# A change to a kernel

A Trainium2 kernel in raw Bass. Each change is traced through the code before it is run; then its result is given, and at the end why.

## The inputs

From the reference program:

~~~python
D_MODEL = 2048
BATCH = 1
SEQ = 256
DEPTH = 1
BRANCH_WIDTH = 1024
N_BRANCHES = 3
BLOCK_Q = 128
NORM_EPS = 1e-6
DA_HEADS = 8
DA_HEAD_DIM = 64
DA_V_DIM = 2 * DA_HEAD_DIM
ML_HEADS = 4
ML_QK_DIM = 128
ML_V_DIM = 256
ML_CONV = 4
ML_CHUNK = 64
ML_QK_WIDTH = 2 * ML_HEADS * ML_QK_DIM
DSA_HEADS = 8
DSA_LATENT = 256
DSA_V_DIM = 128
IDX_HEADS = 16
IDX_DIM = 64
IDX_TOPK_MAX = 256
IN_SPLITS = (
    DA_HEADS * 2 * DA_HEAD_DIM,
    DA_HEADS * 2 * DA_HEAD_DIM,
    DA_HEADS * DA_V_DIM,
    BRANCH_WIDTH,
    ML_QK_WIDTH,
    ML_HEADS * ML_V_DIM,
    2 * ML_HEADS,
    BRANCH_WIDTH,
    BRANCH_WIDTH,
    DSA_HEADS * DSA_LATENT,
    DSA_LATENT,
    IDX_HEADS * IDX_DIM,
    IDX_DIM,
    IDX_HEADS,
    BRANCH_WIDTH,
    N_BRANCHES * D_MODEL,
)
N_IN = sum(IN_SPLITS)
kernel_name = "hybrid_diffattn_mlstm_dsa_gated"
_drawn_inputs = setup_inputs
def setup_inputs(seed: int = 0) -> dict:
    key = jax.random.key(seed)
    ks = jax.random.split(key, 16)
    nrm = jax.random.normal
    f32 = jnp.float32
    x = nrm(ks[0], (BATCH, SEQ, D_MODEL), f32)
    pre_norm_g = 1.0 + 0.02 * nrm(ks[1], (DEPTH, D_MODEL), f32)
    w_in = nrm(ks[2], (DEPTH, D_MODEL, N_IN), f32) * (D_MODEL ** -0.5)
    da_lambda = 0.1 * nrm(ks[3], (DEPTH, 4, DA_HEAD_DIM), f32)
    da_norm_g = 1.0 + 0.02 * nrm(ks[4], (DEPTH, DA_V_DIM), f32)
    ml_conv_w = nrm(ks[5], (DEPTH, ML_CONV, ML_QK_WIDTH), f32) * (ML_CONV ** -0.5)
    ml_conv_b = 0.02 * nrm(ks[6], (DEPTH, ML_QK_WIDTH), f32)
    base = jnp.stack([jnp.zeros((ML_HEADS,), f32), jnp.linspace(3.0, 6.0, ML_HEADS, dtype=f32)])
    ml_gate_b = base[None] + 0.1 * nrm(ks[7], (DEPTH, 2, ML_HEADS), f32)
    ml_norm_g = 1.0 + 0.02 * nrm(ks[8], (DEPTH, ML_V_DIM), f32)
    dsa_kv_norm_g = 1.0 + 0.02 * nrm(ks[9], (DEPTH, DSA_LATENT), f32)
    dsa_ik_norm_g = 1.0 + 0.02 * nrm(ks[10], (DEPTH, IDX_DIM), f32)
    dsa_w_uv = nrm(ks[11], (DEPTH, DSA_HEADS, DSA_LATENT, DSA_V_DIM), f32) * (DSA_LATENT ** -0.5)
    w_branch = nrm(ks[12], (DEPTH, N_BRANCHES, BRANCH_WIDTH, D_MODEL), f32) * (BRANCH_WIDTH ** -0.5)
    w_out = nrm(ks[13], (DEPTH, D_MODEL, D_MODEL), f32) * (D_MODEL ** -0.5)
    post_norm_g = 1.0 + 0.02 * nrm(ks[14], (DEPTH, D_MODEL), f32)
    return {"x": x, "pre_norm_g": pre_norm_g, "w_in": w_in, "da_lambda": da_lambda,
            "da_norm_g": da_norm_g, "ml_conv_w": ml_conv_w, "ml_conv_b": ml_conv_b,
            "ml_gate_b": ml_gate_b, "ml_norm_g": ml_norm_g, "dsa_kv_norm_g": dsa_kv_norm_g,
            "dsa_ik_norm_g": dsa_ik_norm_g, "dsa_w_uv": dsa_w_uv, "w_branch": w_branch,
            "w_out": w_out, "post_norm_g": post_norm_g}
def setup_inputs(seed=0):
    import zlib
    import numpy as np
    out = dict(_drawn_inputs(seed))
    spreads = {}
    factors = {'da_lambda': 8.0,
     'da_norm_g': 4.81,
     'ml_conv_b': 8.0,
     'ml_norm_g': 7.666,
     'dsa_kv_norm_g': 8.0,
     'dsa_ik_norm_g': 3.815,
     'post_norm_g': 3.942}
    for name, (base, spread) in spreads.items():
        noise = np.random.default_rng([zlib.crc32(name.encode()), seed]).standard_normal(out[name].shape)
        drawn = base * np.exp(spread * noise) if base else spread * noise
        out[name] = __import__('jax').numpy.asarray(drawn.astype(out[name].dtype))
    for name, factor in factors.items():
        out[name] = (out[name] * factor).astype(out[name].dtype)
    return out
~~~

## The kernel

This version passes the check below. Parts that the changes do not touch are left out, as marked.

~~~python
import math
from contextlib import ExitStack
import concourse.bass as bass
from concourse import mybir
F32 = mybir.dt.float32
F32R = mybir.dt.float32r
ALU = mybir.AluOpType
ACT = mybir.ActivationFunctionType
AX = mybir.AxisListType
P = 128
D_MODEL = 2048
SEQ = 256
TILES = SEQ // P
# ... lines 14 to 16 left out
BRANCHES = 3
# ... lines 18 to 37 left out
GROUP = 512
UNIT_KT = 2
RING = 4
AHEAD = 4
FULL_UNITS = KT // UNIT_KT
# ... lines 43 to 53 left out
class Part:
    def __init__(self, unit0, group0, turns, units, groups):
        self.unit0, self.group0, self.turns, self.units, self.groups = unit0, group0, turns, units, groups
    def unit(self, i, k):
        return i * self.units + (self.unit0 + k)
    def group(self, i, k):
        return i * self.groups + (self.group0 + k)
    def next(self, turns, units, groups):
        return Part(self.unit0 + self.turns * self.units, self.group0 + self.turns * self.groups,
                    turns, units, groups)
PA0 = Part(0, 0, 1, 2 * FULL_UNITS, 2)
PS = PA0.next(1, FULL_UNITS, 1)
# ... lines 66 to 68 left out
PC = PB.next(4, 2 * FULL_UNITS, 2)
PAIR_UNITS = FULL_UNITS + HALF_UNITS
PP = [PC.next(4, PAIR_UNITS, 2)]
PV = PP[0].next(1, 2, 2)
PP.append(PV.next(4, PAIR_UNITS, 2))
PP.append(PP[1].next(4, PAIR_UNITS, 2))
# ... lines 75 to 80 stand in the diff
    use = (part.unit0 + k) // RING
    small0, small1 = PS.unit0 // RING, PA1.unit0 // RING
    small_uses = min(max(use + 1 - small0, 0), small1 - small0)
    return i * (16 * part.units // RING) + (16 * (use + 1) + 32 * small_uses)
def unit_width(part, k):
    return SMALL if PS.unit0 <= part.unit0 + k < PA1.unit0 else GROUP
class Steps:
    def __init__(self, engine, sem):
        self.engine, self.sem, self.base, self.k, self.per, self.i = engine, sem, 0, 0, 0, 0
# ... lines 90 to 98 left out
def build(nc, x, pre_norm_g, w_in, da_lambda, da_norm_g, ml_conv_w, ml_conv_b, ml_gate_b, ml_norm_g,
          dsa_kv_norm_g, dsa_ik_norm_g, dsa_w_uv, w_branch, w_out, post_norm_g, out):
    with ExitStack() as ctx:
        def sb(name, shape, dt=F32):
            return ctx.enter_context(nc.sbuf_tensor(name, shape, dt))
        def sem(name):
            return ctx.enter_context(nc.semaphore(name))
        xboth = sb("xboth", [P, KT, 2, SEQ], F32R)
        xhi, xlo = xboth[:, :, 0, :], xboth[:, :, 1, :]
        raw = sb("raw", [P, RING, UNIT_KT, GROUP])
        whi = sb("whi", [P, RING, UNIT_KT, GROUP], F32R)
        wlo = sb("wlo", [P, RING, UNIT_KT, GROUP], F32R)
        area0 = sb("area0", [P, TILES, 4096])
# ... lines 112 to 118 left out
        mixed = sb("mixed", [P, TILES, D_MODEL])
        scratch = sb("scratch", [P, 3330])
        small = sb("small", [P, TILES, SMALL])
        ident = sb("ident", [P, P])
# ... lines 123 to 144 left out
        sso, rstdo = tiny[:, 68:76].rearrange("p (t g) -> p t g", t=TILES), tiny[:, 76:78]
# ... lines 146 to 157 left out
        def view(base, at, *shape):
            n = 1
            for s in shape:
                n *= s
            flat = base[:, at:at + n]
            if len(shape) == 2:
                return flat.rearrange("p (a b) -> p a b", a=shape[0])
            if len(shape) == 3:
                return flat.rearrange("p (a b c) -> p a b c", a=shape[0], b=shape[1])
            return flat
# ... lines 168 to 199 left out
        ik_sq = view(area1[:, 1, :], 512, TILES, IDX_DIM)
        ik2 = view(area1[:, 0, :], 512, TILES, 2 * IDX_DIM)
        rows_g = ya_blk[0:KT, 0, 0:P]
        dsa_v = view(area1[:, 0, :], 0, TILES, WIDTH)
        sig = view(area1[:, 1, :], 0, TILES, GROUP)
        prod = view(area1[:, 1, :], 1024, TILES, GROUP)
        room0, room1 = area1[:, 0, 2048:3072], area1[:, 1, 2048:3072]
        iqT = [area0[:, g, 2048:2048 + 4 * SEQ].rearrange("p (j s) -> p j s", j=4) for g in range(2)]
        idx_acc = view(scratch, 2048, 3 * P)
        select = view(scratch, 768, 3 * P)
        idx_relu = view(room1, 0, 2, 3 * P)
        dsa_qT = view(scratch, 2432, 2, SEQ)
        dsa_pT = view(room1, 512, 3 * P)
        dsa_s = view(scratch, 1152, 3 * P)
        dsa_sig = view(scratch, 1536, TILES, P)
# ... lines 215 to 221 stand in the diff
        stream = [[ctx.enter_context(nc.psum_tensor(f"stream{g}{t}", [P, GROUP], F32)) for t in range(TILES)]
                  for g in range(2)]
        M = [ctx.enter_context(nc.psum_tensor(f"mixer{n}", [P, GROUP], F32)) for n in range(4)]
        x_banks = [M[1], M[2], stream[1][0], stream[1][1], M[0], M[1], M[2], M[3]]
        def x_bank(k):
            return {1: M[3], 3: M[0]}.get(k, x_banks[k // 2])
        def out_pair(g):
            return (PP[2].group0 + g) % 2
        iq_group0 = PC.group0 + 2 * IQ_TURN
        iq_banks = [stream[(iq_group0 + j // 2) % 2][j % 2] for j in range(4)]
# ... lines 232 to 236 left out
        raw_landed = [sem(f"raw_landed{n}") for n in range(RING)]
        uv_landed = sem("uv_landed")
        end_landed = sem("end_landed")
        stored = sem("stored")
        whi_ready = sem("whi_ready")
        wlo_ready, pool_split = sem("wlo_ready"), sem("pool_split")
        units_done = sem("units_done")
# ... lines 244 to 272 left out
        gate_tanh, prod_ready, mixed_added, iw_fetched = (sem("gate_tanh"), sem("prod_ready"), sem("mixed_added"),
                                                          sem("iw_fetched"))
        iq_block, iq_taken = sem("iq_block"), sem("iq_taken")
        idx_scores, idx_relu_ready, idx_added = sem("idx_scores"), sem("idx_relu_ready"), sem("idx_added")
        dsa_turned = sem("dsa_turned")
        dsa_qhi_ready, dsa_qlo_ready = sem("dsa_qhi_ready"), sem("dsa_qlo_ready")
        dsa_logits, dsa_negmax, dsa_exp = sem("dsa_logits"), sem("dsa_negmax"), sem("dsa_exp")
# ... lines 280 to 290 stand in the diff
        w_in_d = w_in[0].rearrange("(k p) n -> p k n", p=P)
        w_branch_d = [w_branch[0, b].rearrange("(k p) n -> p k n", p=P) for b in range(BRANCHES)]
        w_out_d = w_out[0].rearrange("(k p) n -> p k n", p=P)
        block = ctx.enter_context(nc.Block())
        @block.sync
        def _(sp):
            def load_group(units, part, i, k0, source, col, ahead=False, waited=False):
                for u in range(units):
                    k = k0 + u
                    slot = (part.unit0 + k) % RING
                    if not (waited and u == 0):
                        sp.wait_ge(wlo_ready, part.unit(i, k) - RING + 1 + (ahead and u == units - 1))
                    sp.dma_start(raw[:, slot, :, :],
                                 source[:, UNIT_KT * u:UNIT_KT * (u + 1), bass.ds(col, GROUP)]
                                 ).then_inc(raw_landed[slot], 16)
            def load_small(u):
                slot = (PS.unit0 + u) % RING
                sp.wait_ge(wlo_ready, PS.unit(0, u) - RING + 1)
                for at, col, n in ((KV0, COL_DSA_KV, DSA_LATENT), (IK0, COL_IK, IDX_DIM + IDX_HEADS),
                                   (IF0, COL_ML_IF, 2 * ML_HEADS)):
                    sp.dma_start(raw[:, slot, :, at:at + n],
                                 w_in_d[:, UNIT_KT * u:UNIT_KT * (u + 1), col:col + n]
                                 ).then_inc(raw_landed[slot], 16)
            def load_x(n):
                part_of_x = slice(X_PIECES[n][0] * X_COLS, X_PIECES[n][1] * X_COLS)
                sp.dma_start(x_sb[:, :, part_of_x], x_d[:, :, part_of_x]).then_inc(x_landed[n], 16)
            def load_first(u, halves=(slice(None),)):
                if u >= RING:
                    sp.wait_ge(wlo_ready, u - RING + 1)
                for j in halves:
                    sp.dma_start(raw[:, u % RING, j, :],
                                 w_in_d[:, UNIT_KT * u:UNIT_KT * (u + 1), COL_A:COL_A + GROUP][:, j, :]
                                 ).then_inc(half_landed[u] if j == 0 else raw_landed[u % RING], 16)
# ... lines 324 to 336 left out
            sp.dma_start(rows[0:32, :], ml_conv_w[0].rearrange("j (b d) -> (j b) d", d=P)).then_inc(rows_landed, 16)
            sp.dma_start(rows[32:40, :], ml_conv_b[0].rearrange("(b d) -> b d", d=P)).then_inc(rows_landed, 16)
            load_group(FULL_UNITS, PA0, 0, FULL_UNITS, w_in_d, COL_A + GROUP)
            for to, of in ((lam_in[:, :, :].rearrange("p a b -> p (a b)"), da_lambda[0].rearrange("a b -> (a b)")),
                           (da_g[:, :], da_norm_g[0]), (ml_g[:, :], ml_norm_g[0]), (kv_g[:, :], dsa_kv_norm_g[0]),
                           (ik_g[:, :], dsa_ik_norm_g[0]), (gate_b[:, :], ml_gate_b[0].rearrange("a b -> (a b)"))):
                sp.dma_start(to, of.partition_broadcast(P)).then_inc(consts_landed, 16)
# ... lines 344 to 350 left out
            for turn0, col in ((0, COL_ML_QKV), (2, COL_ML_OZ)):
                if turn0 == 2:
                    sp.wait_ge(rows_stored, 16)
# ... lines 354 to 366 left out
            for b in range(BRANCHES):
                if b == 1:
                    for g in range(2):
                        slot = (PV.unit0 + g) % RING
                        sp.wait_ge(wlo_ready, PV.unit0 + g - RING + 1)
                        for c in range(2):
                            if c == 1:
                                sp.wait_ge(uv_landed, 16 * (g + 1))
                            sp.dma_start(raw[:, slot, c, :].rearrange("p (h v) -> p h v", v=P),
                                         dsa_w_uv[0, 4 * g:4 * g + 4, c * P:(c + 1) * P].rearrange("h p v -> p h v")
                                         ).then_inc(raw_landed[slot] if c else uv_landed, 16)
                if b == BRANCHES - 1:
                    break
                with sp.Fori(0, PP[b].turns) as i:
                    load_group(FULL_UNITS, PP[b], i, 0, w_in_d, i * GROUP + (COL_GATES + b * D_MODEL), ahead=True)
                    load_group(HALF_UNITS, PP[b], i, FULL_UNITS, w_branch_d[b], i * GROUP, waited=True)
            for i in range(PP[2].turns):
                load_group(FULL_UNITS, PP[2], i, 0, w_in_d, i * GROUP + (COL_GATES + 2 * D_MODEL), ahead=True)
                if i == TILES:
                    sp.dma_start(post_g, post_norm_g[0].partition_broadcast(P)).then_inc(end_landed, 16)
                load_group(HALF_UNITS, PP[2], i, FULL_UNITS, w_branch_d[2], i * GROUP, waited=True)
# ... lines 388 to 399 stand in the diff
        def _(pool):
            steps = Steps(pool, pool_step)
            steps.step(nc.gpsimd.memset(ident[:, :], 0.0))
            nc.gpsimd.affine_select(out=ident[:, :], in_=ident[:, :], compare_op=ALU.not_equal, fill=1.0, base=0,
                                    pattern=[[-1, P]], channel_multiplier=1).then_inc(masks_ready, 1)
# ... lines 405 to 413 left out
            for to, at, n in ((kv_sq, KV0, DSA_LATENT), (ik_sq, IK0, IDX_DIM)):
# ... lines 415 to 420 left out
            with pool.Fori(0, PC.turns) as i:
                pool.wait_ge(units_done, PC.unit(i, 0))
# ... lines 423 to 429 left out
                nc.gpsimd.tensor_copy(guard_h, guard[:, :, bass.ds(i, 1)].rearrange("p t h -> p (t h)")
                                      ).then_inc(ml_fetched, 1)
                pool.wait_ge(ml_exp, i + 1)
                diagonals = ml_E.rearrange("p (c n) -> p c n", n=P)[:, 0:3:2, :]
# ... lines 434 to 439 stand in the diff
            fetch_iw(IW0)
# ... lines 441 to 446 stand in the diff
                pool.wait_ge(whi_ready, part.unit(i, n) + 1)
                nc.gpsimd.tensor_tensor(wlo[:, slot, :, :], raw[:, slot, :, :], whi[:, slot, :, :].bitcast(F32),
                                        ALU.subtract).then_inc(pool_split, 1)
        @block.scalar
        def _(act):
            def round_unit(part, i, k):
                n = k + AHEAD
                slot = (part.unit0 + n) % RING
                width = unit_width(part, n)
                act.wait_ge(raw_landed[slot], landed_count(part, i, n))
                if part.unit0 + n >= RING:
                    act.wait_ge(units_done, part.unit(i, n) - RING + 1)
                nc.scalar.activation(whi[:, slot, :, 0:width], raw[:, slot, :, 0:width], ACT.Copy
                                     ).then_inc(whi_ready, 1)
            def take_group(part, i, k_end, bank_pair, to, width=GROUP):
                act.wait_ge(units_done, part.unit(i, k_end))
                for t in range(TILES):
                    nc.scalar.activation(to[t], stream[bank_pair][t][:, 0:width], ACT.Copy, scale=rstdx[:, t:t + 1]
# ... lines 465 to 467 left out
            nc.scalar.activation(cols[:, 40:56], M[0][:, 0:KT], ACT.Copy).then_inc(cols_ready, 1)
            act.wait_ge(cols_ready, 1)
            def x_high(k):
                nc.scalar.activation(xhi[:, k, :], x_bank(k)[:, (k % 2) * SEQ:(k % 2 + 1) * SEQ], ACT.Copy,
                                     scale=cols[:, 40 + k:41 + k]).then_inc(xhi_ready, 1)
            def round_half(u, j):
                act.wait_ge(raw_landed[u] if j else half_landed[u], 16)
# ... lines 475 to 481 left out
            for j in range(UNIT_KT):
                act.wait_ge(x_turned, UNIT_KT + j + 1)
# ... lines 484 to 535 left out
            nc.scalar.activation(cols[:, 0:40], M[3][:, 0:40], ACT.Copy).then_inc(cols_ready, 1)
            act.wait_ge(row_ready, 2)
            nc.scalar.activation(row_c, row_c, ACT.Exp, scale=-1.0).then_inc(row_act, 1)
# ... lines 539 to 546 left out
            for i in range(PB.turns):
                for s in range(2):
                    h = i * 2 + s
                    for u in range(FULL_UNITS):
# ... lines 551 to 553 left out
                        if u == 1:
                            nc.scalar.activation(da_sig, area0[:, :, bass.ds(h * P + 3 * WIDTH, P)], ACT.Tanh,
                                                 scale=0.5).then_inc(da_tz, 1)
# ... lines 557 to 564 left out
                        if u == 6:
                            act.wait_ge(da_aT_psum, h + 1)
                            nc.scalar.activation(da_aT, M[3][:, 0:3 * P], ACT.Copy).then_inc(da_aT_ready, 1)
# ... lines 568 to 570 left out
            def round_ya(b):
                act.wait_ge(ya_turned, b + 1)
                nc.scalar.activation(yhi[:, 2 * b:2 * b + 2, :], ya_T[b % 2], ACT.Copy).then_inc(yhi_ready, 1)
            def mlstm_turn(i, take):
                for v in range(2 * FULL_UNITS):
# ... lines 576 to 581 left out
                    if v == 4:
                        act.wait_ge(ml_conv, i + 1)
                        nc.scalar.activation(ml_sT, ml_cT, ACT.Tanh, scale=0.5).then_inc(ml_ts, 1)
                        act.wait_ge(ml_arg, i * 2 + 2)
                        nc.scalar.activation(ml_E, ml_E, ACT.Exp).then_inc(ml_exp, 1)
                    if v == 11:
                        act.wait_ge(ml_gated, i + 1)
                        nc.scalar.activation(ml_to, area1[:, :, bass.ds(i * ML_V + 2 * WIDTH, ML_V)], ACT.Tanh,
                                             scale=0.5).then_inc(ml_toz, 1)
                        nc.scalar.activation(ml_tz, area1[:, :, bass.ds(i * ML_V + 3 * WIDTH, ML_V)], ACT.Tanh,
                                             scale=0.5).then_inc(ml_toz, 1)
# ... lines 593 to 598 left out
                    if v == 13:
                        if i > 0:
                            act.wait_ge(ml_squared, i * TILES)
                        for t in range(TILES):
                            act.wait_ge(ml_h_ready, i * 2 + t + 3)
                            nc.scalar.activation(ml_sq[:, t, :], area1[:, t, WIDTH + i * ML_V:WIDTH + (i + 1) * ML_V],
                                                 ACT.Square, accum_out=ml_ss[:, i, t:t + 1]).then_inc(ml_squared, 1)
# ... lines 606 to 618 left out
            def gates(part, i, n0):
                act.wait_ge(units_done, part.unit(i, FULL_UNITS))
                act.wait_ge(prod_ready, i * 2 + (2 * n0 + 2))
                for t in range(TILES):
                    nc.scalar.activation(sig[:, t, :], stream[part.group0 % 2][t][:, :], ACT.Tanh,
                                         scale=half_rstdx[:, t:t + 1]).then_inc(gate_tanh, 1)
# ... lines 625 to 641 left out
            nc.scalar.activation(chi[:, :, :], cT, ACT.Copy).then_inc(chi_ready, 1)
# ... lines 643 to 647 left out
            def round_y(b, turned):
                nc.scalar.activation(yhi[:, 2 * b:2 * b + 2, :], turned, ACT.Copy).then_inc(yhi_ready, 1)
# ... lines 650 to 652 left out
            for g in range(2):
                round_unit(PV, 0, g)
                act.wait_ge(units_done, PV.unit0 + g + 1)
                for t in range(TILES):
                    nc.scalar.activation(dsa_v[:, t, g * GROUP:(g + 1) * GROUP], stream[(PV.group0 + g) % 2][t][:, :],
                                         ACT.Copy).then_inc(v_taken, 1)
            act.wait_ge(dsa_turned, 1)
            nc.scalar.activation(dsa_qhi[:, :, :], dsa_qT[:, :, P:], ACT.Copy).then_inc(dsa_qhi_ready, 1)
            for i in range(PP[1].turns):
                for v in range(PAIR_UNITS):
# ... lines 663 to 665 left out
                    if u == 5 and h < DSA_HEADS - 1:
                        act.wait_ge(dsa_logits, h + 1)
                        act.wait_ge(dsa_turned, h + 2)
                        nc.scalar.activation(dsa_qhi[:, :, :], dsa_qT[:, :, P:], ACT.Copy).then_inc(dsa_qhi_ready, 1)
                    if u == 2:
# ... lines 671 to 676 left out
                        nc.scalar.activation(dsa_sig, area0[:, :, bass.ds(h * P + 3 * WIDTH, P)], ACT.Tanh,
                                             scale=0.5).then_inc(dsa_tz, 1)
                    if u == 3:
                        act.wait_ge(dsa_pT_psum, h + 1)
                        nc.scalar.activation(dsa_pT, M[2][:, 0:3 * P], ACT.Copy).then_inc(dsa_pT_ready, 1)
# ... lines 682 to 693 stand in the diff
                    round_unit(PP[2], i, v)
                    if i == 0 and v in (0, 4):
                        for b in range(v // 2, v // 2 + 2):
                            act.wait_ge(y_turned, 4 + b + 1)
                            round_y(b, yc_T[b // 2][:, 2 * (b % 2):2 * (b % 2) + 2, :])
                    if v == FULL_UNITS - 1:
                        gates(PP[2], i, 8)
            for v in range(PAIR_UNITS):
                round_unit(PP[2], PP[2].turns - 1, v)
                if v == FULL_UNITS - 1:
                    gates(PP[2], PP[2].turns - 1, 8)
                if v >= FULL_UNITS - 1:
                    act.wait_ge(units_done, PP[2].unit(PP[2].turns - 1, FULL_UNITS))
                    for b in MERGED_AT[v]:
# ... lines 708 to 725 stand in the diff
                        act.wait_ge(out_ms, t + 1)
# ... lines 727 to 732 stand in the diff
            def turn_block(to, of, n):
                p, c = n // 4, n % 4
                return nc.vector.transpose(to[c * 32:(c + 1) * 32, :, :, p * 32:(p + 1) * 32],
                                           of[p * 32:(p + 1) * 32, :, :, c * 32:(c + 1) * 32])
            def split_unit(part, i, k):
                n = k + AHEAD
                slot = (part.unit0 + n) % RING
                width = unit_width(part, n)
                dve.wait_ge(whi_ready, part.unit(i, n) + 1)
                nc.vector.tensor_tensor(wlo[:, slot, :, 0:width], raw[:, slot, :, 0:width],
                                        whi[:, slot, :, 0:width].bitcast(F32), ALU.subtract).then_inc(wlo_ready, 1)
            def split_after_pool(part, i, k):
                n = k + AHEAD
                slot = (part.unit0 + n) % RING
                dve.wait_ge(whi_ready, part.unit(i, n) + 1)
                dve.wait_ge(pool_split, AFTER_POOLED.index((part, i, k)) + 1)
                nc.vector.tensor_tensor(wlo[:, slot, :, :], raw[:, slot, :, :], whi[:, slot, :, :].bitcast(F32),
                                        ALU.subtract).then_inc(wlo_ready, 2)
# ... lines 751 to 757 left out
            nc.vector.memset(spare[7], 0.0).then_inc(gate_tanh, 2)
            nc.vector.memset(spare[8], 0.0).then_inc(prod_ready, 2)
# ... lines 760 to 766 left out
            def split_half(u, j):
                dve.wait_ge(whi_ready if j else half_whi, u + 1)
                nc.vector.tensor_tensor(wlo[:, u, j, :], raw[:, u, j, :], whi[:, u, j, :].bitcast(F32),
                                        ALU.subtract).then_inc(wlo_ready if j else half_wlo, 1)
# ... lines 771 to 788 left out
            nc.vector.tensor_scalar(rstdx, ssx, 1.0 / D_MODEL, EPS, ALU.mult, ALU.add).then_inc(msx_ready, 1)
# ... lines 790 to 853 left out
            def turn_prep(n):
# ... lines 855 to 857 left out
                to, of = slice(c * 32, (c + 1) * 32), slice(p * 32, (p + 1) * 32)
# ... lines 859 to 882 left out
            nc.vector.tensor_tensor(row_c, row_c, row_b, ALU.add).then_inc(row_ready, 1)
# ... lines 884 to 894 left out
            for i in range(PB.turns):
                steps.enter(0, 2 * 7)
                for s in range(2):
                    h = i * 2 + s
                    for u in range(FULL_UNITS):
# ... lines 900 to 910 left out
                        if u == 3 and h == DA_HEADS - 1:
                            dve.wait_ge(rows_squared, 1)
                            for n, to in enumerate((acol, guard)):
                                nc.vector.tensor_copy(to, rows_T[:, n, :, 0:ML_HEADS]).then_inc(cols_spread, 1)
# ... lines 915 to 931 left out
                        if u == 4:
# ... lines 933 to 936 left out
                            for t, a, n in ((0, 0, P), (1, P, 2 * P)):
                                steps.step(nc.vector.tensor_scalar(da_a[:, a:a + n], da_s[:, 0, a:a + n],
                                                                   da_rsum_c[:, 2 * t:2 * t + 1], None, ALU.mult))
                                nc.vector.scalar_tensor_tensor(da_a[:, a:a + n], da_s[:, 1, a:a + n],
                                                               da_rsum_c[:, 2 * t + 1:2 * t + 2], da_a[:, a:a + n],
                                                               ALU.mult, ALU.add).then_inc(da_attn, 1)
# ... lines 943 to 949 left out
            nc.vector.tensor_scalar(da_ss, da_ss, 1.0 / DA_V, EPS, ALU.mult, ALU.add).then_inc(da_ms, 1)
# ... lines 951 to 976 left out
            def take_iq(g):
                for j in range(4):
                    if j < 3:
                        dve.wait_ge(iq_block, 3 * g + j + 1)
                    else:
                        dve.wait_ge(units_done, PC.unit(IQ_TURN, (g + 1) * FULL_UNITS))
                    nc.vector.tensor_reduce(iqT[g][:, j, TOPK:], iq_banks[j][:, 0:2 * LATE].rearrange("p (a s) -> p s a", a=2),
                                            AX.X, ALU.add).then_inc(iq_taken, 1)
                nc.vector.memset(spare[0], 0.0).then_inc(banks_free, TILES)
            def mlstm_turn(i, take):
                for v in range(2 * FULL_UNITS):
# ... lines 988 to 1016 left out
                    if v == 3:
                        nc.vector.tensor_scalar(ml_E[:, 0:SEQ], ml_negM[:, bass.ds(i, 1), :].rearrange("p h s -> p (h s)"),
                                                acol_h[:, 0:1], 0.0, ALU.add, ALU.min).then_inc(ml_arg, 1)
                        nc.vector.tensor_scalar(ml_E[:, SEQ:], ml_negM[:, bass.ds(i, 1), P:].rearrange("p h s -> p (h s)"),
                                                acol_h[:, 1:2], 0.0, ALU.add, ALU.min).then_inc(ml_arg, 1)
# ... lines 1022 to 1056 left out
            nc.vector.tensor_scalar(ml_ss, ml_ss, 1.0 / ML_V, EPS, ALU.mult, ALU.add).then_inc(ml_ms, 1)
# ... lines 1058 to 1065 left out
            def gate_branch(part, i, n0):
                dve.wait_ge(units_done, part.unit(i, PAIR_UNITS))
                dve.wait_ge(gate_tanh, i * 2 + (2 * n0 + 4))
                for t in range(TILES):
                    columns = mixed[:, t, bass.ds(i * GROUP, GROUP)]
                    nc.vector.scalar_tensor_tensor(prod[:, t, :] if n0 else columns, sig[:, t, :], 1.0,
                                                   stream[(part.group0 + 1) % 2][t][:, :], ALU.add, ALU.mult
                                                   ).then_inc(prod_ready, 1)
                if n0:
                    for t in range(TILES):
                        dve.wait_ge(prod_ready, i * 2 + (2 * n0 + t + 3))
                        columns = mixed[:, t, bass.ds(i * GROUP, GROUP)]
                        nc.vector.tensor_tensor(columns, columns, prod[:, t, :], ALU.add).then_inc(mixed_added, 1)
# ... lines 1079 to 1088 left out
            for i in range(IDX_TURNS):
                for v in range(PAIR_UNITS):
# ... lines 1091 to 1104 left out
                    if u == 2:
                        dve.wait_ge(idx_relu_ready, p * 2 + 2)
                        dve.wait_ge(iw_fetched, p + 1)
                        for e in range(2):
                            dve.wait_ge(idx_added, p * 4 + (2 * e + 1))
                            for t, a, n in ((0, 0, P), (1, P, 2 * P)):
                                nc.vector.scalar_tensor_tensor(idx_acc[:, a:a + n], idx_relu[:, e, a:a + n],
                                                               iw_pair[:, t, e:e + 1], idx_acc[:, a:a + n],
                                                               ALU.mult, ALU.add).then_inc(idx_added, 1)
# ... lines 1114 to 1154 left out
            dve.wait_ge(prod_ready, 2 + 2 * PP[0].turns)
# ... lines 1156 to 1220 left out
            def turn_mixed(c, n):
                if n == 0:
                    dve.wait_ge(mixed_added, 2 * (PP[1].turns + c + 1))
                last = turn_block(merged_T[c].rearrange("p k (t s) -> p k t s", t=TILES),
                                  mixed[:, :, c * GROUP:(c + 1) * GROUP].rearrange("p t (k d) -> p k t d", d=P), n)
                if n == 15:
                    last.then_inc(merged_turned, 1)
            dve.wait_ge(mixed_added, 2 * PP[1].turns)
            for i in range(PP[2].turns - 1):
                for v in range(PAIR_UNITS):
                    if (PP[2], i, v) in AFTER_POOLED:
                        split_after_pool(PP[2], i, v)
                    elif (PP[2], i, v) not in POOLED:
                        split_unit(PP[2], i, v)
# ... lines 1235 to 1238 left out
                        for b in range(2 * v - 10, 2 * v - 8):
                            split_y(b, yc_T[b // 2][:, 2 * (b % 2):2 * (b % 2) + 2, :], 8 + b + 1)
                    if i > 0 and v < 8:
                        for n in range(2):
                            turn_mixed(i - 1, 2 * v + n)
# ... lines 1244 to 1251 stand in the diff
                split_unit(PP[2], PP[2].turns - 1, v)
                if v < 8:
                    for n in range(2):
                        turn_mixed(2, 2 * v + n)
                if v >= FULL_UNITS - 1:
                    for b in MERGED_AT[v]:
                        merged_low(b)
            gate_branch(PP[2], PP[2].turns - 1, 8)
            def take_out(g, t):
                columns = slice(g * GROUP, (g + 1) * GROUP)
                dve.wait_ge(out_ss, TILES * g + t + 1)
# ... lines 1263 to 1276 stand in the diff
            steps.step(nc.vector.tensor_reduce(rstdo, sso[:, :, 0:ROW_OUT - 1], AX.X, ALU.add))
            for t in range(TILES):
                nc.vector.tensor_scalar(rstdo[:, t:t + 1], rstdo[:, t:t + 1], 1.0 / D_MODEL, EPS, ALU.mult, ALU.add
                                        ).then_inc(out_ms, 1)
            for t in range(TILES):
                take_out(ROW_OUT - 1, t)
                dve.wait_ge(out_std, t + 1)
# ... lines 1284 to 1290 stand in the diff
                                                   ALU.mult, ALU.add).then_inc(y_dve, 1)
        @block.tensor
        def _(pe):
            def multiply(part, i, k, u, units, bank_pair, left_hi, left_lo, width=GROUP, tiles=range(TILES)):
                slot = (part.unit0 + k) % RING
                pe.wait_ge(wlo_ready, part.unit(i, k) + 1)
                for j in range(UNIT_KT):
                    kt = UNIT_KT * u + j
                    first, final = kt == 0, kt == UNIT_KT * units - 1
                    for t in tiles:
                        to = stream[bank_pair][t][:, 0:width]
                        tokens = slice(t * P, (t + 1) * P)
                        high, low = whi[:, slot, j, 0:width], wlo[:, slot, j, 0:width]
                        nc.tensor.matmul(to, left_hi[:, kt, tokens], high, start=first, stop=False)
                        nc.tensor.matmul(to, left_hi[:, kt, tokens], low, start=False, stop=False)
                        last = nc.tensor.matmul(to, left_lo[:, kt, tokens], high, start=False, stop=final)
                if tiles[-1] == TILES - 1:
                    last.then_inc(units_done, 1)
                elif final:
                    last.then_inc(out_first_done, 1)
            def multiply_early(u, j):
                kt = UNIT_KT * u + j
# ... lines 1313 to 1318 left out
                pe.wait_ge(xhi_ready, kt + 1)
# ... lines 1320 to 1326 left out
                else:
                    pe.wait_ge(xlo_ready, kt + 1)
                    times(xlo, high)
                    pe.wait_ge(wlo_ready if j else half_wlo, u + 1)
                    last = times(xhi, low)
                if j == UNIT_KT - 1:
                    last.then_inc(units_done, 1)
# ... lines 1334 to 1341 left out
            nc.tensor.transpose(M[0][:, 0:KT], rows_g[:, :], ident[0:KT, 0:KT]).then_inc(cols_turned, 1)
            keep_busy(2)
            def turn_x(b):
# ... lines 1345 to 1349 left out
                for j in range(2):
                    if b == 1 and j == 1:
                        pe.wait_ge(cols_ready, 1)
                    for t in range(TILES):
                        kt = 2 * b + j
# ... lines 1355 to 1367 left out
            for u in range(EARLY, FULL_UNITS):
                pe.wait_ge(xlo_ready, UNIT_KT * u + 2)
# ... lines 1370 to 1388 left out
            nc.tensor.transpose(M[3][:, 0:40], rows[:, :], ident[0:40, 0:40]).then_inc(conv_turned, 1)
# ... lines 1390 to 1421 left out
            def project_iq(v, blocks):
                g, u = v // FULL_UNITS, v % FULL_UNITS
                slot = (PC.unit0 + v) % RING
                pe.wait_ge(wlo_ready, PC.unit(IQ_TURN, v) + 1)
                for j in blocks:
# ... lines 1427 to 1433 left out
                    for c in range(UNIT_KT):
                        kt = UNIT_KT * u + c
# ... lines 1436 to 1444 left out
                if 3 in blocks:
                    last.then_inc(units_done, 1)
# ... lines 1447 to 1482 left out
            def gate_units(part, i, v, n0):
                if v == 0:
                    pe.wait_ge(gate_tanh, i * 2 + (2 * n0 + 2))
                multiply(part, i, v, v, FULL_UNITS, part.group0 % 2, xhi, xlo)
            def branch_units(part, i, v, n0, ylo_count):
                if v == FULL_UNITS:
                    pe.wait_ge(prod_ready, i * 2 + (2 * n0 + 2))
# ... lines 1490 to 1520 left out
            pe.wait_ge(gate_tanh, 2 + 2 * PP[0].turns)
            multiply(PV, 0, 0, 0, 1, PV.group0 % 2, chi, clo)
            pe.wait_ge(prod_ready, 2 + 2 * PP[0].turns)
            multiply(PV, 0, 1, 0, 1, (PV.group0 + 1) % 2, chi, clo)
            pe.wait_ge(v_taken, 2)
            with pe.Fori(0, PP[1].turns) as i:
                for v in range(PAIR_UNITS):
# ... lines 1528 to 1533 left out
                    if u == 1:
# ... lines 1535 to 1540 left out
                        for c in range(2):
                            to = M[1][:, P:3 * P]
# ... lines 1543 to 1546 left out
                    if u == 3:
                        pe.wait_ge(dsa_exp, h * 2 + 2)
                        for b in range(3):
                            last = nc.tensor.transpose(M[2][:, b * P:(b + 1) * P], dsa_s[:, b * P:(b + 1) * P],
                                                       ident[:, :])
                        last.then_inc(dsa_pT_psum, 1)
                    if u == 4:
                        pe.wait_ge(v_taken, 4)
                        pe.wait_ge(dsa_pT_ready, h + 1)
                        pe.wait_ge(dsa_y, h * 2 + 1)
                        of_head = bass.ds(h * P, P)
                        nc.tensor.matmul(M[3][:, 0:P], dsa_pT[:, 0:P], dsa_v[:, 0, of_head], start=True, stop=True)
                        for t in range(TILES):
# ... lines 1560 to 1572 stand in the diff
                        gate_units(PP[2], i, v, 8)
                    else:
                        branch_units(PP[2], i, v, 8, 13)
            with pe.Fori(0, PP[2].turns - 1) as i:
                pair_turn(i)
            for v in range(PAIR_UNITS):
                if v < FULL_UNITS:
# ... lines 1580 to 1602 stand in the diff
                             tiles=(t,))
_INS = ["x", "pre_norm_g", "w_in", "da_lambda", "da_norm_g", "ml_conv_w", "ml_conv_b", "ml_gate_b", "ml_norm_g",
        "dsa_kv_norm_g", "dsa_ik_norm_g", "dsa_w_uv", "w_branch", "w_out", "post_norm_g"]
def kernel(**inputs):
    import numpy as np
# ... lines 1608 to 1615 left out
    out = nc.dram_tensor("out_0", (1, SEQ, D_MODEL), F32, kind="ExternalOutput").ap()
# ... lines 1617 to 1619 left out
~~~

## The check

Each version is built for the chip and then run in the instruction-level simulator with its race detector on. The run must end, and the outputs must be finite and agree with the reference within bounds. A version can fail by a data race, a semaphore race, a deadlock, NaN or inf, wrong values, a read of memory that it has not written, or a refusal by the build. The simulator fills memory that was never written with NaN and refuses most reads of bytes that still belong to an earlier tile.

## Change 1, to the kernel above

~~~diff
--- before.py
+++ after.py
@@ -75,6 +75,9 @@
 PO = PP[2].next(1, 4 * FULL_UNITS, 4)
 ALL_UNITS = PO.unit0 + PO.units
 LAST_KEPT = RING
+OUT_UNITS = ([(g, u) for g in range(2) for u in range(6)] + [(g, u) for g in range(2) for u in range(6, FULL_UNITS)]
+             + [(g, u) for g in range(2, 4) for u in range(FULL_UNITS)])
+OUT_TURNED = {k: range(2 * k, 2 * k + 2) for k in range(8)}
 POOLED = [(PP[1], PP[1].turns - 1, v) for v in (7, 9, 11)] + [(PP[2], 0, v) for v in (1, 3, 5)]
 AFTER_POOLED = [(PP[1], PP[1].turns - 1, v) for v in (8, 10)] + [(PP[2], 0, v) for v in (0, 2, 4, 6)]
 def landed_count(part, i, k):
@@ -215,7 +218,7 @@
         yb_T = [view(room0, 0, 4, SEQ), view(scratch, 768, 4, SEQ)]
         yc_T = [view(area0[:, c, :], 2048, 4, SEQ) for c in range(2)]
         MERGED_AT = {7: (0,), 8: (1,), 9: (2, 3), 10: (4,), 11: (5,)}
-        merged_T = [view(area0[:, c // 2, :], 1024 * (c % 2), 4, SEQ) for c in range(3)]
+        merged_T = [view(area0[:, c // 2, :], 1024 * (c % 2), 4, SEQ) for c in range(4)]
         out_sb = area0[:, :, 0:D_MODEL]
         x_again = area0[:, :, D_MODEL:2 * D_MODEL]
         post_g = area1[:, 0, D_MODEL:2 * D_MODEL]
@@ -280,11 +283,12 @@
         dsa_pT_psum, dsa_pT_ready = sem("dsa_pT_psum"), sem("dsa_pT_ready")
         chi_ready, clo_ready, v_taken = sem("chi_ready"), sem("clo_ready"), sem("v_taken")
         dsa_out, dsa_y, dsa_tz = sem("dsa_out"), sem("dsa_y"), sem("dsa_tz")
-        merged_turned, merged_psum = sem("merged_turned"), sem("merged_psum")
+        merged_turned = sem("merged_turned")
         merged_hi, merged_lo = sem("merged_hi"), sem("merged_lo")
         out_taken, out_ss, out_ms, out_std = sem("out_taken"), sem("out_ss"), sem("out_ms"), sem("out_std")
         rstdo_ready = sem("rstdo_ready")
         out_first_done, y_dve = sem("out_first_done"), sem("y_dve")
+        y_scaled, y_pool = sem("y_scaled"), sem("y_pool")
         ROW_OUT = D_MODEL // GROUP
         x_d = x[0].rearrange("(t p) d -> p t d", p=P)
         out_d = out[0].rearrange("(t p) d -> p t d", p=P)
@@ -388,12 +392,16 @@
                 if i < TILES:
                     sp.wait_ge(ylo_ready, 13)
                     sp.dma_start(x_again[:, i, :], x_d[:, i, :]).then_inc(end_landed, 16)
-            for g in range(ROW_OUT):
-                load_group(FULL_UNITS, PO, 0, g * FULL_UNITS, w_out_d, g * GROUP)
+            for k, (g, u) in enumerate(OUT_UNITS):
+                slot = (PO.unit0 + k) % RING
+                sp.wait_ge(wlo_ready, PO.unit(0, k) - RING + 1)
+                sp.dma_start(raw[:, slot, :, :],
+                             w_out_d[:, UNIT_KT * u:UNIT_KT * (u + 1), g * GROUP:(g + 1) * GROUP]
+                             ).then_inc(raw_landed[slot], 16)
             for t in range(TILES):
-                for g in range(ROW_OUT):
+                for g in range(t, ROW_OUT):
                     columns = slice(g * GROUP, (g + 1) * GROUP)
-                    sp.wait_ge(y_dve, t * ROW_OUT + g + 1)
+                    sp.wait_ge(y_dve, t * (ROW_OUT - 1) + g + 1)
                     sp.dma_start(out_d[:, t, columns], out_sb[:, t, columns]).then_inc(stored, 16)
             sp.wait_ge(stored, 16 * TILES * ROW_OUT)
         @block.gpsimd
@@ -434,6 +442,11 @@
                 nc.gpsimd.tensor_tensor(diagonals, diagonals, upper[:, :].unsqueeze(1).broadcast_to([P, 2, P]),
                                         ALU.mult).then_inc(ml_E_ready, 1)
                 pool.wait_ge(ml_h_ready, i * 2 + 4)
+            def finish_block():
+                to = out_sb[:, 1, 0:GROUP]
+                pool.wait_ge(end_landed, 48)
+                pool.wait_ge(y_scaled, 1)
+                nc.gpsimd.tensor_tensor(to, to, x_again[:, 1, 0:GROUP], ALU.add).then_inc(y_pool, 1)
             def fetch_iw(at):
                 nc.gpsimd.tensor_copy(iw_pair, small[:, :, bass.ds(at, 2)]).then_inc(iw_fetched, 1)
             pool.wait_ge(banks_free, 4 + 2 * (PC.group0 + 6))
@@ -441,6 +454,7 @@
             with pool.Fori(0, IDX_HEADS // 2 - 1) as p:
                 pool.wait_ge(idx_added, p * 4 + 5)
                 fetch_iw(p * 2 + (IW0 + 2))
+            finish_block()
             for part, i, k in POOLED:
                 n = k + AHEAD
                 slot = (part.unit0 + n) % RING
@@ -682,12 +696,8 @@
                     if v == FULL_UNITS - 1:
                         gates(PP[1], i, 4)
             def merged_high(b):
-                if b < 6:
-                    act.wait_ge(merged_turned, b // 2 + 1)
-                    turned = merged_T[b // 2][:, 2 * (b % 2):2 * (b % 2) + 2, :]
-                else:
-                    act.wait_ge(merged_psum, b - 5)
-                    turned = M[b % 4][:, :].rearrange("p (k s) -> p k s", k=2)
+                act.wait_ge(merged_turned, b // 2 + 1)
+                turned = merged_T[b // 2][:, 2 * (b % 2):2 * (b % 2) + 2, :]
                 nc.scalar.activation(xhi[:, 2 * b:2 * b + 2, :], turned, ACT.Copy).then_inc(merged_hi, 1)
             for i in range(PP[2].turns - 1):
                 for v in range(PAIR_UNITS):
@@ -708,18 +718,17 @@
                         merged_high(b)
             act.wait_ge(lam_sum_ready, 2)
             nc.scalar.activation(sqrt_first, one, ACT.Sqrt)
-            for g in range(ROW_OUT):
-                for u in range(FULL_UNITS):
-                    if g == 0 and u == 2:
-                        for b in range(6, 8):
-                            merged_high(b)
-                    if PO.unit0 + g * FULL_UNITS + u + AHEAD < ALL_UNITS:
-                        round_unit(PO, 0, g * FULL_UNITS + u)
-                for t in range(TILES):
+            for k, (g, u) in enumerate(OUT_UNITS):
+                if PO.unit0 + k + AHEAD < ALL_UNITS:
+                    round_unit(PO, 0, k)
+                if k == 8:
+                    for b in range(6, 8):
+                        merged_high(b)
+                for t in range(TILES) if u == FULL_UNITS - 1 else ():
                     if g == ROW_OUT - 1 and t == 0:
                         act.wait_ge(out_first_done, 1)
                     else:
-                        act.wait_ge(units_done, PO.unit0 + (g + 1) * FULL_UNITS)
+                        act.wait_ge(units_done, PO.unit(0, k) + 1)
                     nc.scalar.activation(mixed[:, t, 0:GROUP], stream[out_pair(g)][t][:, :], ACT.Square,
                                          accum_out=sso[:, t, g:g + 1]).then_inc(out_ss, 1)
                     if g == ROW_OUT - 1:
@@ -727,6 +736,12 @@
                         act.wait_ge(out_ss, TILES * g + t + 1)
                         nc.scalar.activation(rstdo[:, t:t + 1], sso[:, t, g:g + 1], ACT.Sqrt, scale=1.0 / D_MODEL,
                                              bias=rstdo[:, t:t + 1]).then_inc(out_std, 1)
+            act.wait_ge(out_taken, TILES)
+            act.wait_ge(rstdo_ready, TILES)
+            nc.scalar.activation(out_sb[:, 1, 0:GROUP], out_sb[:, 1, 0:GROUP], ACT.Copy, scale=rstdo[:, 1:2]
+                                 ).then_inc(y_scaled, 1)
+            act.wait_ge(y_pool, 1)
+            nc.scalar.dma_start(out_d[:, 1, 0:GROUP], out_sb[:, 1, 0:GROUP]).then_inc(stored, 16)
         @block.vector
         def _(dve):
             steps = Steps(dve, dve_step)
@@ -1244,8 +1259,7 @@
                 gate_branch(PP[2], i, 8)
             def merged_low(b):
                 dve.wait_ge(merged_hi, b + 1)
-                turned = (merged_T[b // 2][:, 2 * (b % 2):2 * (b % 2) + 2, :] if b < 6
-                          else M[b % 4][:, :].rearrange("p (k s) -> p k s", k=2))
+                turned = merged_T[b // 2][:, 2 * (b % 2):2 * (b % 2) + 2, :]
                 nc.vector.tensor_tensor(xlo[:, 2 * b:2 * b + 2, :], turned,
                                         xhi[:, 2 * b:2 * b + 2, :].bitcast(F32), ALU.subtract).then_inc(merged_lo, 1)
             for v in range(PAIR_UNITS):
@@ -1263,14 +1277,15 @@
                 nc.vector.tensor_tensor(out_sb[:, t, columns], stream[out_pair(g)][t][:, :], post_g[:, columns],
                                         ALU.mult).then_inc(out_taken, 1)
             dve.wait_ge(end_landed, 48)
-            for g in range(ROW_OUT):
-                for u in range(FULL_UNITS):
-                    if g == 0 and u == 2:
-                        for b in range(6, 8):
-                            merged_low(b)
-                    if PO.unit0 + g * FULL_UNITS + u + AHEAD < ALL_UNITS:
-                        split_unit(PO, 0, g * FULL_UNITS + u)
-                if g < ROW_OUT - 1:
+            for k, (g, u) in enumerate(OUT_UNITS):
+                if PO.unit0 + k + AHEAD < ALL_UNITS:
+                    split_unit(PO, 0, k)
+                for n in OUT_TURNED.get(k, ()):
+                    turn_mixed(3, n)
+                if k == 9:
+                    for b in range(6, 8):
+                        merged_low(b)
+                if u == FULL_UNITS - 1 and g < ROW_OUT - 1:
                     for t in range(TILES):
                         take_out(g, t)
             dve.wait_ge(out_ss, TILES * (ROW_OUT - 1))
@@ -1284,7 +1299,7 @@
                 nc.vector.reciprocal(rstdo[:, t:t + 1], rstdo[:, t:t + 1]).then_inc(rstdo_ready, 1)
                 dve.wait_ge(rstdo_ready, t + 1)
                 dve.wait_ge(out_taken, TILES * (ROW_OUT - 1) + t + 1)
-                for g in range(ROW_OUT):
+                for g in range(t, ROW_OUT):
                     to = out_sb[:, t, g * GROUP:(g + 1) * GROUP]
                     nc.vector.scalar_tensor_tensor(to, to, rstdo[:, t:t + 1],
                                                    x_again[:, t, g * GROUP:(g + 1) * GROUP],
@@ -1560,13 +1575,6 @@
                             last = nc.tensor.matmul(M[3][:, P:2 * P], dsa_pT[:, (1 + t) * P:(2 + t) * P],
                                                     dsa_v[:, t, of_head], start=(t == 0), stop=(t == 1))
                         last.then_inc(dsa_out, 1)
-            def turn_merged(b):
-                for j in range(2):
-                    for t in range(TILES):
-                        kt = 2 * b + j
-                        last = nc.tensor.transpose(M[b % 4][:, j * SEQ + t * P:j * SEQ + (t + 1) * P],
-                                                   mixed[:, t, kt * P:(kt + 1) * P], ident[:, :])
-                last.then_inc(merged_psum, 1)
             def pair_turn(i):
                 for v in range(PAIR_UNITS):
                     if v < FULL_UNITS:
@@ -1580,23 +1588,19 @@
                     gate_units(PP[2], PP[2].turns - 1, v, 8)
                 else:
                     branch_units(PP[2], PP[2].turns - 1, v, 8, 13)
-            for g in range(ROW_OUT):
+            for k, (g, u) in enumerate(OUT_UNITS):
+                if u == 0:
+                    if g == 0:
+                        pe.wait_ge(gate_tanh, 2 + 2 * 4 * BRANCHES)
+                    elif g == 1:
+                        pe.wait_ge(prod_ready, 2 + 2 * 4 * BRANCHES)
+                    else:
+                        pe.wait_ge(out_taken, TILES * (g - 1))
+                        pe.wait_ge(out_ss, TILES * (g - 1))
                 if g == 0:
-                    pe.wait_ge(gate_tanh, 2 + 2 * 4 * BRANCHES)
-                elif g == 1:
-                    pe.wait_ge(prod_ready, 2 + 2 * 4 * BRANCHES)
-                else:
-                    pe.wait_ge(out_taken, TILES * (g - 1))
-                    pe.wait_ge(out_ss, TILES * (g - 1))
-                for u in range(FULL_UNITS):
-                    if g == 0:
-                        pe.wait_ge(merged_lo, u + 1)
-                    if g < ROW_OUT - 1 or u < FULL_UNITS - LAST_KEPT:
-                        multiply(PO, 0, g * FULL_UNITS + u, u, FULL_UNITS, out_pair(g), xhi, xlo)
-                    if g == 0 and u == 1:
-                        pe.wait_ge(mixed_added, 2 * 4 * (BRANCHES - 1))
-                        for b in range(6, 8):
-                            turn_merged(b)
+                    pe.wait_ge(merged_lo, u + 1)
+                if g < ROW_OUT - 1 or u < FULL_UNITS - LAST_KEPT:
+                    multiply(PO, 0, k, u, FULL_UNITS, out_pair(g), xhi, xlo)
             for t in range(TILES):
                 for u in range(FULL_UNITS - LAST_KEPT, FULL_UNITS):
                     multiply(PO, 0, (ROW_OUT - 1) * FULL_UNITS + u, u, FULL_UNITS, out_pair(ROW_OUT - 1), xhi, xlo,
~~~

### Trace

1. The hunks, in order.
- Module: `OUT_UNITS` (32 pairs (g, u)) and `OUT_TURNED` (k 0..7, two blocks each).
- `merged_T` grows to 4 views. The fourth is `area0[:, 1, 1024:2048]`.
- Semaphores: `merged_psum` goes; `y_scaled` and `y_pool` come.
- sync: `w_out` loads follow `OUT_UNITS`; the stores cover 7 blocks, with new `y_dve` counts.
- gpsimd: `finish_block` is defined, then called between the `fetch_iw` loop and the `POOLED` loop.
- scalar: `merged_high` reads only SBUF. The output loop is reordered, `merged_high(6)` and `merged_high(7)` run at k == 8, and a tail scales `out_sb[:, 1, 0:512]` and stores it.
- vector: `merged_low` reads only SBUF. `turn_mixed(3, n)` is added for k 0..7, `merged_low(6)` and `merged_low(7)` run at k == 9, and the final loop starts at g = t.
- tensor: `turn_merged` is removed and the output loop follows `OUT_UNITS`.

2. The unit order by hand, with KT = 16 and `FULL_UNITS` = 8. k 0..5 is g0 u0..5; k 6..11 is g1 u0..5; k 12,13 is g0 u6,7; k 14,15 is g1 u6,7; k 16..23 is g2; k 24..31 is g3. That makes 32 units, equal to `PO`'s 4 * 8. The last tensor loop uses `(ROW_OUT - 1) * FULL_UNITS + u` = 28..31 for u 4..7, which matches `OUT_UNITS[28..31]`. The sync loop writes slot `(PO.unit0 + k) % RING` after `wlo_ready` reaches `PO.unit(0, k) - 3`, meaning that unit k-4 is split. Ring, rounding and splitting all index by k, so they agree.

3. PSUM: do interleaved g0 and g1 break accumulation? `out_pair(0)` and `out_pair(1)` are the two different stream pairs, so four separate banks. `start` falls only on kt 0 and `final` on kt 15 of each group. By the Trainium skill's page on PSUM, a first matmul clears bits only in its own bank, so g1's start at k = 6 leaves g0's sums alone. At k = 16 the tensor engine waits for `out_taken` 2 and `out_ss` 2, met by the readers at k = 13. At k = 24 it waits for 4 of each, met after k = 15. Closed.

4. The fourth merged block. `turn_mixed(3, 0)` waits for `mixed_added` at 2 * (4 + 3 + 1) = 16, the full total after `gate_branch(PP[2], PP[2].turns - 1, 8)`, which stands earlier on the vector engine. Block n = 15 at k = 7 raises `merged_turned` to 4. The scalar engine at k = 8 has passed `round_unit`, which needs `units_done` for unit 8. Hence the last gate matmuls reading `xhi[:, 12:16]` are finished before it is overwritten. `merged_high(7)` waits for `merged_turned` 4, which needs vector k = 7, whose split needs scalar `round_unit` at k = 7, already passed. No cycle there.

5. `merged_low(6)` and `merged_low(7)` at vector k = 9 wait for `merged_hi` 7 and 8. The tensor engine waits for `merged_lo` 7 at k = 12 and 8 at k = 13. Its unit 12 needs the split at vector k = 8 and unit 13 the split at k = 9, before the merged work. Before k = 12 no unit reads kt above 11. g1 u6 at k = 14 follows those waits in queue order. Closed.

6. Does `take_out` overwrite live merged data? `out_sb[:, 1, 1024:2048]` is `merged_T[3]`. The first `take_out` is at k = 13, after `merged_low(7)`, which waited for the scalar reads through `merged_hi`; its wait for `out_ss` reaches a square at k = 13, and through it the matmuls behind `merged_lo` 8, so `merged_low(7)` is complete. Closed. Whether an earlier tenant of `area0[:, 1, 1024:2048]` is still live at k = 0 lies partly in omitted lines. The vector engine has by then passed `units_done` for all of `PP[2]`, so earlier tensor-engine reads are complete.

7. Final counts. `y_dve` for t = 0 is 1..4; for t = 1, g 1..3 it gives 5..7, and sync waits for `t * 3 + g + 1` = 5, 6, 7. `stored` receives 7 * 16 from sync and 16 from scalar, and the single wait is for all 128, so no subset can meet it. The block (t = 1, g = 0) is handled by scalar scale, gpsimd add and scalar DMA. The scale waits for `out_taken` 2 (both g0 tiles) and `rstdo_ready` 2. All operands of the gpsimd add are in SBUF. The arithmetic is out * rstd + x, as on the vector engine.

8. Where does gpsimd execute `finish_block`? The printed order is:
`fetch_iw(p * 2 + (IW0 + 2))`, then `finish_block()`, then `for part, i, k in POOLED:`.
The call is outside the `Fori` and ahead of the pooled splits. The question is whether its waits can be met before those splits run. It executes `pool.wait_ge(end_landed, 48)` and `pool.wait_ge(y_scaled, 1)`, and neither gpsimd's add nor anything after it is issued until both pass.

9. Who raises `y_scaled`? Only the scalar tail, after `out_taken` 2 and `rstdo_ready` 2. `rstdo_ready` comes from the vector engine after its whole `PO` loop. Before that the vector engine must pass the `PP[2]` loop. There, at i = 0, v = 0, `(PP[2], i, v) in AFTER_POOLED` selects `split_after_pool`, which waits for `pool_split` at `AFTER_POOLED.index(...) + 1`. With `AFTER_POOLED` = [(PP[1],3,8), (PP[1],3,10), (PP[2],0,0), ...] that is 3.

10. Who raises `pool_split`? In the printed code, only `nc.gpsimd.tensor_tensor(wlo[...]...).then_inc(pool_split, 1)` in the `POOLED` loop, behind `finish_block`. Could an omitted line supply it? The POOLED splits themselves, three units of `PP[1]` and three of `PP[2]`, must be made by gpsimd, since the printed vector branch skips `POOLED` units. Their `wlo` data has no other producer there.

11. The first wait of `finish_block` is stuck as well. `end_landed` reaches 48 by two `x_again` loads and the `post_g` load, issued in sync's `PP[2]` loop. The `post_g` load stands at i == 2, after `load_group` waits on `wlo_ready` for units of `PP[2]` turns 0 to 2. `wlo_ready` stops when the vector engine stops at a pooled unit. So gpsimd stays at `end_landed`, vector at `pool_split`, tensor at `wlo_ready`, scalar at `units_done`, and sync at `wlo_ready`. The cycle does not depend on timing.

12. The reordered output phase checks out on paper, but it is never reached. The cycle gpsimd (`end_landed`, then `y_scaled`) → output phase → vector → `pool_split` → gpsimd is certain on every schedule and is met near the end of `PP[1]`, before any new data access of the change. No operand of the added instructions appears illegal for its engine. The forecast is a hang caused by the place of the `finish_block()` call.

Verdict before the run: it deadlocks (chance of passing: 2 in 100).

### Result

The version deadlocked.

~~~text
DeadlockException: Deadlock detected!
simulate(): machine quiescent with 29 timeline(s) still parked — deadlock:
  core 0 I-1013: parked on SemWait { wait: SyncWait { sync_type: semaphore, id: 120, ant_name: Some("wlo_ready"), wait_mode: sem_ge_imm, wait_value: Some(298), wait_reg: None }, receive_overhead_ns: 0 }
  core 0 I-1279: parked on SemWait { wait: SyncWait { sync_type: semaphore, id: 117, ant_name: Some("end_landed"), wait_mode: sem_ge_imm, wait_value: Some(48), wait_reg: None }, receive_overhead_ns: 8 }
  core 0 I-2682: parked on SemWait { wait: SyncWait { sync_type: semaphore, id: 113, ant_name: Some("raw_landed1"), wait_mode: sem_ge_imm, wait_value: Some(1280), wait_reg: None }, receive_overhead_ns: 4 }
  core 0 I-4946: parked on SemWait { wait: SyncWait { sync_type: semaphore, id: 121, ant_name: Some("pool_split"), wait_mode: sem_ge_imm, wait_value: Some(1), wait_reg: None }, receive_overhead_ns: 11 }
  core 0 I-8159: parked on SemWait { wait: SyncWait { sync_type: semaphore, id: 120, ant_name: Some("wlo_ready"), wait_mode: sem_ge_reg, wait_value: None, wait_reg: Some("PE_tmp_8156") }, receive_overhead_ns: 29 }
[cut]
~~~

## Trying a fix

Steps 8 to 11 found it: I-1279 holds gpsimd at `end_landed` 48 inside `finish_block()`, ahead of the `POOLED` loop. The message puts the vector engine earlier than step 9 did: `pool_split` 1 is (`PP[1]`, 3, 8), the first `AFTER_POOLED` entry. The call must follow the pooled splits.

~~~diff
--- before.py
+++ after.py
@@ -455,5 +455,4 @@
                 pool.wait_ge(idx_added, p * 4 + 5)
                 fetch_iw(p * 2 + (IW0 + 2))
-            finish_block()
             for part, i, k in POOLED:
                 n = k + AHEAD
@@ -462,4 +461,5 @@
                 nc.gpsimd.tensor_tensor(wlo[:, slot, :, :], raw[:, slot, :, :], whi[:, slot, :, :].bitcast(F32),
                                         ALU.subtract).then_inc(pool_split, 1)
+            finish_block()
         @block.scalar
         def _(act):
~~~

All six pooled splits now precede the waits for `end_landed` and `y_scaled`, so the vector engine can go through `PP[2]`, in which sync's loads raise `end_landed` to 48, and reach the output phase that raises `y_scaled`. No later gpsimd work is held back. The risk is a fault in the reordered output phase, which has not yet run, or an undisclosed tenant of the fourth `merged_T` view. The printed counts, `stored` at 128 and `y_dve` at 7, balance, so a pass is likely. Chance of passing: 90 in 100.

The patched version failed with a data race.

~~~text
RaceCondition: Single-core race (core 0)
WRITE(mixed) without proper synchronization with prior op WRITE(mixed) which is Activation instruction #645, but this WRITE is only synchronized with Activation instructions through #642.
Prior Instruction I-2918 : ACT Activation wait:S[units_done]>=360 out=[dt.float32@mixed_set:[[4096, 128], [1, 512]], dt.float32@tiny_set+68:[[168, 128], [1, 1]]] in=[dt.float32@stream10_set:[[512, 128], [1, 512]], 0, 1, 0] func=ActivationFunctionType.Square  update:S[out_ss]++1
Current Instruction I-2928 : ACT Activation wait:S[units_done]>=362 out=[dt.float32@mixed_set:[[4096, 128], [1, 512]], dt.float32@tiny_set+69:[[168, 128], [1, 1]]] in=[dt.float32@stream00_set:[[512, 128], [1, 512]], 0, 1, 0] func=ActivationFunctionType.Square  update:S[out_ss]++1
Prior Instruction Traceback:
  File
~~~

### A second try, on top of the first

The deadlock is gone, and a race it hid now shows. I-2918 and I-2928 are the t = 0 `Square` writes for g0 and g1: `tiny_set`+68 and +69 are `sso[:, 0, 0]` and `sso[:, 0, 1]`. Both dump their elements into `mixed[:, 0, 0:GROUP]`. The second waits for `units_done` 362 (k = 15), the first for 360 (k = 13). In the old order g0's `out_ss` held `take_out(0, t)`, which preceded g1's splits on the vector engine, so g1's `units_done` implied g0's squares. `OUT_UNITS` breaks that chain: unit 15 is split at k = 11, before either square. The write for t = 1 has the same gap. A repair can make g1's squares wait for g0's completion. A wait on `out_ss` does so and leaves the unit order alone. For g2 and g3 the chain through the splits still holds; one rule covers them.

~~~diff
--- before.py
+++ after.py
@@ -730,4 +730,6 @@
                     else:
                         act.wait_ge(units_done, PO.unit(0, k) + 1)
+                    if g > 0 and t == 0:
+                        act.wait_ge(out_ss, TILES * g)
                     nc.scalar.activation(mixed[:, t, 0:GROUP], stream[out_pair(g)][t][:, :], ACT.Square,
                                          accum_out=sso[:, t, g:g + 1]).then_inc(out_ss, 1)
~~~

Before group g's first square, exactly TILES * g squares have been issued, all earlier on the scalar engine, so the wait is always met and covers both tiles' previous writes. No count changes and no cycle appears, because those squares need only work already ordered before them. What remains is the untested tail: the scale, the gpsimd add and the scalar store, whose printed waits cover each hand-over. A further hidden fault is possible but less likely than a pass. Chance of passing: 88 in 100.

The patched version passed the check.

The first run shows the moved call ends the deadlock; the second, that the added wait clears the race. Neither was run on a chip. The patch cures both and keeps the change; the wait also repeats order that g2 and g3 already had, and holds g1's t = 0 square for g0's t = 1 square. Of "which preceded g1's splits": formerly `take_out(0, t)` preceded only the splits of g1's last four units, 12 to 15, which sufficed.

## Why change 1 failed

The first fault turns on queue order, read from the code: a queue cannot pass a wait whose increment depends on a later instruction of the same queue. Before the change, nothing in gpsimd's printed tail waited for the output phase, so the pooled splits followed the `fetch_iw` loop directly. A chip would hang too (not run): the Trainium skill's page "Debugging Trainium Hangs" names an unsatisfiable set of semaphore waits as a usual cause.

The second fault turns on completion order. For the race detector, two scalar-engine writes to the same bytes need a wait that reaches the first one's completion, or an explicit drain between them, even when, as in the printed code, nobody reads the squares back from `mixed`. The sums go to separate columns of `sso`, so in the printed code no output depends on the order of these two writes; the added wait supplies the order that the check asks for. Place in the scalar queue is not such a wait for the race detector. Before the change the order came indirectly: the square's `out_ss`, `take_out`, the later splits on the vector engine, then `units_done`. The interleaved unit order put g1's remaining splits ahead of g0's `take_out`, so it came apart.

The trace in hindsight. The trace's forecast of a deadlock was right, by the real cause; steps 8 to 11 decided it.

Step 11 is wrong in two places. "the vector engine stops at a pooled unit": it skips `POOLED` units and stops at the `AFTER_POOLED` entry with v = 8 of `PP[1]`. "scalar at `units_done`": no listed wait is on `units_done`; scalar is the one on `raw_landed1` 1280.

Step 10's "three units of `PP[1]` and three of `PP[2]`" counts the entries of `POOLED`, not the units split. Each entry splits `n = k + AHEAD`, and with 12 units in a turn only v = 7 of `PP[1]` stays in `PP[1]` (unit 11). The other five splits are units 1, 3, 5, 7 and 9 of `PP[2]`.

Step 12's "checks out on paper" did not survive the first try's run. Step 3 checked the banks but not the shared target `mixed[:, t, 0:GROUP]`, where the race lay. The first try's forecast expected a pass and named a fault in the output phase only as a risk. Step 6 left an earlier tenant of `area0` open on omitted lines; the patched version ran through that phase without a report.

To carry over. When a late-phase helper is added to an engine's queue, trace each of its waits back, through the other engines too, and see whether the increment depends on an instruction that still stands behind it on that queue. When work is reordered, also look for every buffer that successive steps overwrite, discarded outputs included, and find the wait that ordered those writes before.
